# Earlier preparation of the first output tiles during attention, with the staging pools moved to the right side and the last layer's row buffers shifted

A Trainium2 kernel in Tile, reviewed for correctness before it was run.

## The reference

~~~python
import math
import jax, jax.numpy as jnp
from jax import lax
import numpy as np
D_MODEL = 1024
BATCH = 1
SEQ = 2048
DEPTH = 2
DEC_BATCH = 1
DEC_SEQ = 512
PAST_LEN = 128
MIX_WIDTH = D_MODEL
POOL_WIDTH = MIX_WIDTH // 2
ATTN_WIDTH = MIX_WIDTH - POOL_WIDTH
POOL_WINDOWS = (2, 4, 8, 16)
N_POOL_GROUPS = len(POOL_WINDOWS)
POOL_GROUP_DIM = POOL_WIDTH // N_POOL_GROUPS
DIFF_HEAD_DIM = 64
N_HEADS = ATTN_WIDTH // (2 * DIFF_HEAD_DIM)
V_HEAD_DIM = 2 * DIFF_HEAD_DIM
ROPE_THETA = 10000.0
Q_BLOCK = 128
NORM_EPS = 1e-6
SUBLN_EPS = 1e-5
IN_WIDTH = 2 * POOL_WIDTH + 4 * ATTN_WIDTH
SPLIT_POINTS = (POOL_WIDTH, 2 * POOL_WIDTH, 2 * POOL_WIDTH + ATTN_WIDTH,
                2 * POOL_WIDTH + 2 * ATTN_WIDTH, 2 * POOL_WIDTH + 3 * ATTN_WIDTH)
kernel_name = "hybrid_pool_diffattn_encoder"
def rms_norm(x, g, eps=NORM_EPS):
    xf = x.astype(jnp.float32)
    y = xf * lax.rsqrt(jnp.mean(xf * xf, axis=-1, keepdims=True) + eps)
    return (y * g.astype(jnp.float32)).astype(x.dtype)
def rope(x, S):
    dh = x.shape[-1]
    pos = jnp.arange(S, dtype=jnp.float32)
    inv_freq = ROPE_THETA ** (-jnp.arange(0, dh, 2, dtype=jnp.float32) / dh)
    ang = pos[:, None] * inv_freq[None, :]
    cos = jnp.concatenate([jnp.cos(ang), jnp.cos(ang)], -1)[None, :, None, None, :].astype(x.dtype)
    sin = jnp.concatenate([jnp.sin(ang), jnp.sin(ang)], -1)[None, :, None, None, :].astype(x.dtype)
    x1, x2 = jnp.split(x, 2, axis=-1)
    return x * cos + jnp.concatenate([-x2, x1], axis=-1) * sin
def multiscale_pool(u, pool_w, pool_scale):
    B, S, _ = u.shape
    uf = u.astype(jnp.float32).reshape(B, S, N_POOL_GROUPS, POOL_GROUP_DIM)
    cs = jnp.concatenate([jnp.zeros((B, 1, N_POOL_GROUPS, POOL_GROUP_DIM), jnp.float32),
                          jnp.cumsum(uf, axis=1)], axis=1)
    t = jnp.arange(S)
    means = []
    for g, w in enumerate(POOL_WINDOWS):
        lo = jnp.clip(t - w // 2, 0, S)
        hi = jnp.clip(t - w // 2 + w, 0, S)
        csg = cs[:, :, g]
        s = jnp.take(csg, hi, axis=1) - jnp.take(csg, lo, axis=1)
        means.append(s / (hi - lo).astype(jnp.float32)[None, :, None])
    diff = (jnp.stack(means, axis=2) - uf).astype(u.dtype)
    out = jnp.einsum('bsgc,gcd->bsgd', diff, pool_w).reshape(B, S, POOL_WIDTH)
    return out * pool_scale
def diff_attention(q, k, v, lam, subln_g, lambda_init):
    B, S, H, _, dh = q.shape
    nblk = S // Q_BLOCK
    qb = q.reshape(B, nblk, Q_BLOCK, H, 2, dh).transpose(1, 0, 2, 3, 4, 5)
    scale = dh ** -0.5
    def block(qblk):
        s = jnp.einsum('bqhcd,bkhcd->bhcqk', qblk, k,
                       preferred_element_type=jnp.float32) * scale
        p = jax.nn.softmax(s, axis=-1)
        a = p[:, :, 0] - lam * p[:, :, 1]
        return jnp.einsum('bhqk,bkhe->bqhe', a.astype(v.dtype), v)
    o = lax.map(block, qb)
    o = o.transpose(1, 0, 2, 3, 4).reshape(B, S, H, V_HEAD_DIM)
    o = rms_norm(o, subln_g, SUBLN_EPS) * (1.0 - lambda_init)
    return o.reshape(B, S, ATTN_WIDTH)
def layer(x, l, pre_g, w_in, pool_w, pool_scale, lq1, lk1, lq2, lk2, subln_g, w_out, post_g):
    B, S, _ = x.shape
    h = rms_norm(x, pre_g)
    proj = h @ w_in
    u, zp, q, k, v, za = jnp.split(proj, SPLIT_POINTS, axis=-1)
    pool_out = multiscale_pool(u, pool_w, pool_scale) * jax.nn.silu(zp)
    q = rope(q.reshape(B, S, N_HEADS, 2, DIFF_HEAD_DIM), S)
    k = rope(k.reshape(B, S, N_HEADS, 2, DIFF_HEAD_DIM), S)
    v = v.reshape(B, S, N_HEADS, V_HEAD_DIM)
    lambda_init = 0.8 - 0.6 * math.exp(-0.3 * l)
    lam = (jnp.exp(jnp.sum(lq1.astype(jnp.float32) * lk1.astype(jnp.float32)))
           - jnp.exp(jnp.sum(lq2.astype(jnp.float32) * lk2.astype(jnp.float32)))
           + lambda_init)
    attn_out = diff_attention(q, k, v, lam, subln_g, lambda_init) * jax.nn.silu(za)
    y = jnp.concatenate([pool_out, attn_out], axis=-1) @ w_out
    return x + rms_norm(y, post_g)
def trunk(x, pre_norm_g, w_in, pool_w, pool_scale, lambda_q1, lambda_k1,
          lambda_q2, lambda_k2, subln_g, w_out, post_norm_g):
    for l in range(DEPTH):
        x = layer(x, l, pre_norm_g[l], w_in[l], pool_w[l], pool_scale[l],
                  lambda_q1[l], lambda_k1[l], lambda_q2[l], lambda_k2[l],
                  subln_g[l], w_out[l], post_norm_g[l])
    return x
def setup_inputs(seed: int = 0) -> dict:
    key = jax.random.key(seed)
    ks = jax.random.split(key, 14)
    f32 = jnp.float32
    return {
        "x_prompt": jax.random.normal(ks[0], (BATCH, SEQ, D_MODEL), f32),
        "x_sample": jax.random.normal(ks[1], (DEC_BATCH, DEC_SEQ, D_MODEL), f32),
        "pre_norm_g": 1.0 + 0.02 * jax.random.normal(ks[2], (DEPTH, D_MODEL), f32),
        "w_in": jax.random.normal(ks[3], (DEPTH, D_MODEL, IN_WIDTH), f32) * D_MODEL ** -0.5,
        "pool_w": jax.random.normal(ks[4], (DEPTH, N_POOL_GROUPS, POOL_GROUP_DIM, POOL_GROUP_DIM), f32) * POOL_GROUP_DIM ** -0.5,
        "pool_scale": 1.0 + 0.02 * jax.random.normal(ks[5], (DEPTH, POOL_WIDTH), f32),
        "lambda_q1": 0.1 * jax.random.normal(ks[6], (DEPTH, DIFF_HEAD_DIM), f32),
        "lambda_k1": 0.1 * jax.random.normal(ks[7], (DEPTH, DIFF_HEAD_DIM), f32),
        "lambda_q2": 0.1 * jax.random.normal(ks[8], (DEPTH, DIFF_HEAD_DIM), f32),
        "lambda_k2": 0.1 * jax.random.normal(ks[9], (DEPTH, DIFF_HEAD_DIM), f32),
        "subln_g": 1.0 + 0.02 * jax.random.normal(ks[10], (DEPTH, V_HEAD_DIM), f32),
        "w_out": jax.random.normal(ks[11], (DEPTH, MIX_WIDTH, D_MODEL), f32) * MIX_WIDTH ** -0.5,
        "post_norm_g": 1.0 + 0.02 * jax.random.normal(ks[12], (DEPTH, D_MODEL), f32),
    }
def reference(x_prompt, x_sample, pre_norm_g, w_in, pool_w, pool_scale, lambda_q1, lambda_k1,
              lambda_q2, lambda_k2, subln_g, w_out, post_norm_g):
    y_prompt = trunk(x_prompt, pre_norm_g, w_in, pool_w, pool_scale, lambda_q1, lambda_k1,
                     lambda_q2, lambda_k2, subln_g, w_out, post_norm_g)
    y_sample = trunk(x_sample, pre_norm_g, w_in, pool_w, pool_scale, lambda_q1, lambda_k1,
                     lambda_q2, lambda_k2, subln_g, w_out, post_norm_g)
    return (y_prompt, y_sample)
_drawn_inputs = setup_inputs
def setup_inputs(seed=0):
    import zlib
    import numpy as np
    out = dict(_drawn_inputs(seed))
    spreads = {}
    factors = {'pool_scale': 3.444, 'lambda_q2': 2.851, 'subln_g': 3.72, 'post_norm_g': 2.752}
    for name, (base, spread) in spreads.items():
        noise = np.random.default_rng([zlib.crc32(name.encode()), seed]).standard_normal(out[name].shape)
        drawn = base * np.exp(spread * noise) if base else spread * noise
        out[name] = __import__('jax').numpy.asarray(drawn.astype(out[name].dtype))
    for name, factor in factors.items():
        out[name] = (out[name] * factor).astype(out[name].dtype)
    return out
~~~

## The kernel before

This version passed the check below.

Parts that the change does not touch are left out, as marked.

~~~python
import math
from contextlib import ExitStack
import numpy as np
import concourse.bass as bass
import concourse.tile as tile
from concourse import mybir
from concourse._compat import with_exitstack
from concourse.masks import make_identity
F32 = mybir.dt.float32
F32R = mybir.dt.float32r
BF16 = mybir.dt.bfloat16
AF = mybir.ActivationFunctionType
ALU = mybir.AluOpType
AX = mybir.AxisListType
PSUM = bass.MemoryType.PSUM
DRAM = bass.MemoryType.DRAM
P = 128
D = 1024
KT = D // P
DEPTH = 2
H = 4
DH = 64
GROUPS = 4
WINDOWS = (2, 4, 8, 16)
NORM_EPS = 1e-6
SUBLN_EPS = 1e-5
TB = 512
QB = 256
HALO = 8
FILL = 6
AGAIN = 2
RAW = 6
FAST = 1
SLOW = 3
LATER = 8
ONE = 2
PREP = 12
FIRST = 14
LAST = 10
WGAP = 3
LAGS = (1, 3, 3, 1, 4)
QUICK = (0, 1, 1, 0, 0)
EARLY = ("u", "zp")
COLS = {"u": 0, "zp": 512, "q": 1024, "k": 1536, "v": 2048, "za": 2560}
KINDS = ("u", "zp", "k", "v", "q", "za")
def f32(ap):
    return ap.bitcast(F32)
@with_exitstack
def trunk_kernel(ctx: ExitStack, tc: tile.TileContext, a, outs):
    nc = tc.nc
    streams = [
        dict(n="p", S=2048, x=a["x_prompt"], y=outs[0]),
        dict(n="s", S=512, x=a["x_sample"], y=outs[1]),
    ]
    const = ctx.enter_context(tc.tile_pool(name="const", bufs=1))
    small = ctx.enter_context(tc.tile_pool(name="small", bufs=8))
    dram = ctx.enter_context(tc.tile_pool(name="dram", bufs=1, space=DRAM))
    psum = ctx.enter_context(tc.tile_pool(name="psum", bufs=1, space=PSUM))
    BANKS = {"sc": 4, "tr": 2, "ot": 1, "mm": 1}
    taken = dict.fromkeys(BANKS, 0)
    def bank(tag):
        taken[tag] += 1
        return psum.tile([P, TB], F32, name=f"{tag}{taken[tag] % BANKS[tag]}")
    def sbuf(name, bufs, side="left"):
        return tc.tile_pool(name=name, bufs=bufs, side=side, reuse_waits="tile")
    ident = const.tile([P, P], F32, name="ident")
    make_identity(nc, ident)
    ones = const.tile([P, P], F32R, name="ones")
    onef = const.tile([P, 1], F32, name="onef")
    nc.vector.memset(onef, 1.0)
    nc.vector.tensor_copy(ones, onef.to_broadcast([P, P]))
    mhalf = const.tile([P, 8], F32, name="mhalf")
    nc.vector.memset(mhalf, -0.5)
    minus = const.tile([P, 1], F32, name="minus")
    nc.vector.memset(minus, -1.0)
    efix = const.tile([P, GROUPS, 2 * HALO], F32, name="efix")
    for st in streams:
        n, S = st["n"], st["S"]
        st["rstat"] = const.tile([P, S // P, H], F32, name=f"rstat_{n}")
        st["ks"] = [dram.tile([2, 2, 32, 2, 2, S], F32, name=f"ks_{n}{i}") for i in range(2)]
        st["qs"] = [dram.tile([2, 2, 32, 2, 2, S], F32, name=f"qs_{n}{i}") for i in range(2)]
        st["vs"] = [[dram.tile([P, S // P, P], F32, name=f"vs_{n}{h}{i}") for i in range(2)] for h in range(H)]
        st["gs"] = [dram.tile([P, S], F32, name=f"gs_{n}{h}") for h in range(H)]
        st["zs"] = [dram.tile([P, S], F32, name=f"zs_{n}{g}") for g in range(GROUPS)]
        st["us"] = [dram.tile([P, S], F32, name=f"us_{n}{g}") for g in range(GROUPS)]
        st["mp"] = dram.tile([P, GROUPS, 2, S], F32, name=f"mp_{n}")
        st["mh"] = dram.tile([P, H, S], F32, name=f"mh_{n}")
        st["xs"] = dram.tile([S, D], F32, name=f"xs_{n}")
        st["ys"] = dram.tile([S, D], F32, name=f"ys_{n}")
    pr, sa = streams
    def split(hi, lo, src, hi_eng, lo_eng):
        if hi_eng is nc.scalar:
            nc.scalar.activation(hi, src, AF.Copy)
        elif hi_eng is nc.gpsimd:
            nc.gpsimd.tensor_scalar(hi, src, 1.0, 0.0, op0=ALU.mult, op1=ALU.add)
        else:
            nc.vector.tensor_copy(hi, src)
        lo_eng.tensor_tensor(lo, src, f32(hi), op=ALU.subtract)
    def layer_consts(l, c, p):
        lam_init = 0.8 - 0.6 * math.exp(-0.3 * l)
        if l == 0:
            nc.sync.dma_start(efix, a["efix"])
        lt = p["t"].tile([P, 4 * P], F32, name="ra")[:, : 4 * DH].rearrange("p (i n) -> p i n", i=4)
        for i, k in enumerate(("lambda_q1", "lambda_k1", "lambda_q2", "lambda_k2")):
            nc.sync.dma_start(lt[:, i, :], a[k][l : l + 1, :].to_broadcast([P, DH]))
        prod = p["t"].tile([P, 4 * P], F32, name="rb")[:, : 2 * DH].rearrange("p (i n) -> p i n", i=2)
        nc.vector.tensor_tensor(prod, lt[:, 0::2, :], lt[:, 1::2, :], op=ALU.mult)
        dots = const.tile([P, 2], F32, name="dots")
        nc.vector.reduce_sum(dots, prod, axis=AX.X)
        ex = const.tile([P, 2], F32, name="ex")
        nc.scalar.activation(ex, dots, AF.Exp)
        nlam = const.tile([P, 1], F32, name="nlam")
# ... lines 113 to 115 left out
        sg = const.tile([P, 1], F32, name="sg")
# ... lines 117 to 119 left out
        psc = const.tile([P, GROUPS], F32, name="psc")
# ... lines 121 to 123 left out
        pwr = p["t"].tile([P, GROUPS * P], F32, name="t1").rearrange("p (g n) -> p g n", g=GROUPS)
        nc.sync.dma_start(pwr, a["pool_w"][l].rearrange("g c d -> c g d"))
        c["pwh"] = const.tile([P, GROUPS, P], F32R, name="pwh")
        c["pwl"] = const.tile([P, GROUPS, P], F32R, name="pwl")
        split(c["pwh"], c["pwl"], pwr, nc.gpsimd, nc.gpsimd)
    def norm_block(l, c, st, tb, ht, xp, hts, early, free=lambda: True, more=None, slow=0):
        src = st["x"] if l == 0 else st["xs"]
        xs, rss = [], []
        def load(t):
            x = (more if t < 3 else xp).tile([P, D], F32, name="xt")
# ... lines 134 to 138 left out
        def stat(t):
            junk = xp.tile([P, D], BF16, name="junk", bufs=1)
            ss = small.tile([P, 1], F32, name="ss")
            nc.scalar.activation(junk, xs[t], AF.Square, accum_out=ss)
            nc.vector.tensor_scalar(ss, ss, 1.0 / D, NORM_EPS, op0=ALU.mult, op1=ALU.add)
            rs = small.tile([P, 1], F32, name="rs")
# ... lines 145 to 157 left out
        def begin():
            hts[st["n"], tb] = hi, lo, cs = [
                ht().tile([P, n, TB], d, name=name) for name, n, d in (("hth", KT, F32R), ("htl", KT, F32R), ("cs", 2, F32))
# ... lines 161 to 194 left out
    def load_raw(l, job, half, p):
        raw = p["wr"].tile([P, 4, 256], F32, name="wr")
        nc.sync.dma_start(raw, a["w_in"][l, 2 * KINDS.index(job[0]) + job[1], :, 4 * half : 4 * half + 4, :])
        return raw
    def load_w(raw, p, hi_eng, lo_eng, later=None):
        wh = p["w"].tile([P, 4, 256], F32R, name="wh")
        wl = p["w"].tile([P, 4, 256], F32R, name="wl")
# ... lines 202 to 206 left out
    def project(st, tb, kind, pair, w, ht, p, tag, halfway):
        hh, hl, cs = ht
        sl = slice(tb * TB, (tb + 1) * TB)
        if kind == "v":
            for t2 in range(2):
# ... lines 212 to 221 left out
                def store(ps=ps, t0=tb * 4 + 2 * t2):
                    r = p["t"].tile([P, TB], F32, name="ra")
                    nc.scalar.activation(r, ps, AF.Copy)
                    yield
                    hl2 = p["t"].tile([P, 2, TB], F32R, name="hl")
# ... lines 227 to 247 left out
    def evacuate(st, sl, kind, pair, sub, ps, cs, raws, p):
        h = 2 * pair + sub
        if kind == "u":
            o = p["t"].tile([P, TB], F32, name="ra")
# ... lines 252 to 254 left out
        if kind in ("za", "zp"):
            th = p["t"].tile([P, TB], F32, name="rb")
            nc.scalar.activation(th, ps, AF.Tanh, scale=0.5)
            o = p["t"].tile([P, TB], F32, name="ra")
# ... lines 259 to 264 left out
        r = p["t"].tile([P, TB], F32, name="ra" if sub == 0 else "rb")
# ... lines 266 to 271 left out
        for x, (r1, r2, op) in enumerate(((raws[0], raws[1], ALU.subtract), (raws[1], raws[0], ALU.add))):
            t1 = p["t"].tile([P, TB], F32, name="t1")
            t2 = p["t"].tile([P, TB], F32, name="t2")
# ... lines 275 to 279 left out
            hl2 = p["t"].tile([P, 2, TB], F32R, name="hl")
# ... lines 281 to 283 left out
            yield
    def stream(l, jobs, nxt, hts, p, hook, later):
        def load(j, raw):
            if j == 1:
                return load_w(raw, p, nc.scalar, nc.vector, later)
# ... lines 289 to 303 left out
    def pool_block(c, st, tb, u_p, t_p, tag):
        S = st["S"]
        for g, w in enumerate(WINDOWS):
            u = u_p.tile([P, TB + 2 * HALO], F32, name="u", bufs=1)
# ... lines 308 to 314 left out
            z = u_p.tile([P, TB], F32, name="z", bufs=1)
            nc.sync.dma_start(z, st["zs"][g][:, tb * TB : (tb + 1) * TB])
            j0, cur, step = HALO - w // 2, u, 1
            while step < w:
                n = TB + w - 2 * step
                nx = u_p.tile([P, TB + 2 * HALO], F32, name="sum")
# ... lines 321 to 331 left out
            df = u_p.tile([P, TB], F32, name="df", bufs=1)
            nc.vector.scalar_tensor_tensor(df, cur[:, j0 : j0 + TB], 1.0 / w, u[:, HALO : HALO + TB], op0=ALU.mult, op1=ALU.subtract)
            yield
            d = u_p.tile([P, 2, TB], F32R, name="dhl", bufs=1)
# ... lines 336 to 342 left out
            mx = u_p.tile([P, TB], F32, name="df", bufs=1)
            nc.vector.scalar_tensor_tensor(mx, ps, c["psc"][:, g : g + 1], z, op0=ALU.mult, op1=ALU.mult)
            yield
            hl = t_p.tile([P, 2, TB], F32R, name="hl")
            split(hl[:, 0], hl[:, 1], mx, nc.scalar, nc.vector)
            nc.sync.dma_start(st["mp"][:, g, :, tb * TB : (tb + 1) * TB], f32(hl))
    def attention(c, p, po, fill):
        EH = 2 * TB
        def load_head(st, h):
            S = st["S"]
            n = min(S, EH)
            if n < EH:
                k = po["kv"].tile([P, 2, TB], F32R, name="k")
# ... lines 356 to 358 left out
                v = po["kv"].tile([P, 2, S // P, P], F32R, name="v")
# ... lines 360 to 365 left out
            for m in range(2):
                for c0 in range(0, S, n):
                    t = p["k"].tile([P, EH], F32R, name="ks")
# ... lines 369 to 372 left out
            for c0 in range(0, S, n):
                for i in range(2):
                    t = p["v"].tile([P, 8, P], F32R, name="v")
# ... lines 376 to 378 left out
        def load_q(st, h, qb):
            q = p["q"].tile([P, 2, 2, QB], F32R, name="q")
# ... lines 381 to 392 left out
        def peak(s, ch):
            if s["nch"] == 1:
                s["nm"] = small.tile([P, 1], F32, name="nm")
                nc.vector.tensor_reduce(s["nm"], s["ps"][ch], axis=AX.X, op=ALU.max, negate=True)
                return
            if ch == 0:
                s["mx"] = small.tile([P, 4], F32, name="mx")
            nc.vector.reduce_max(s["mx"][:, ch : ch + 1], s["ps"][ch], axis=AX.X)
            if ch == s["nch"] - 1:
                s["nm"] = small.tile([P, 1], F32, name="nm")
                nc.vector.tensor_reduce(s["nm"], s["mx"][:, : s["nch"]], axis=AX.X, op=ALU.max, negate=True)
        def expo(s, ch):
            m = s["m"]
            if ch == 0 and m == 0:
                s["b"]["z"][s["qt"]] = small.tile([P, 2, 4], F32, name="zc", bufs=16)
            if s["nch"] == 1:
                if s["qt"] == 0:
                    s["b"][f"e{m}"] = p[f"e{m}"].tile([P, EH], F32, name=f"e{m}")
                s["e"].append(s["b"][f"e{m}"][:, s["qt"] * TB : (s["qt"] + 1) * TB])
            elif ch % 2 == 0:
                s["e"].append(p[f"e{m}"].tile([P, EH], F32, name=f"e{m}"))
            dst = s["e"][ch // 2][:, ch % 2 * TB : (ch % 2 + 1) * TB]
            nc.scalar.activation(dst, s["ps"][ch], AF.Exp, bias=s["nm"], accum_out=s["b"]["z"][s["qt"]][:, m, ch : ch + 1])
        def combine(b, qt):
# ... lines 417 to 419 left out
            r1 = small.tile([P, 1], F32, name="r1")
            nco = small.tile([P, 1], F32, name="nco")
# ... lines 422 to 430 left out
        def flip(b, unit):
# ... lines 432 to 437 left out
            hi = p["at"].tile([P, 2, QB], F32R, name="ath")
            lo = p["at"].tile([P, 2, QB], F32R, name="atl")
# ... lines 440 to 454 left out
        def finish(b):
            st, h, qb, ot = b["st"], b["h"], b["qb"], b["ot"]
            qs = slice(qb * QB, (qb + 1) * QB)
            sq = p["o"].tile([P, QB], F32, name="sq")
            nc.scalar.activation(sq, ot[:, :QB], AF.Square)
            mt = p["o"].tile([P, QB], F32, name="mt")
            nc.vector.scalar_tensor_tensor(mt, ot[:, :QB], c["sg"], b["g"], op0=ALU.mult, op1=ALU.mult)
            nc.sync.dma_start(st["mh"][:, h, qs], mt)
            yield
            yield
            shl = p["o"].tile([P, 2, QB], F32R, name="shl", bufs=2)
            split(shl[:, 0], shl[:, 1], sq, nc.scalar, nc.vector)
            closing.append((b, sq, shl))
        def squares(b, sq, shl):
            ps = bank("tr")
            for i in range(2):
                nc.tensor.matmul(ps[:, :QB], lhsT=ones, rhs=shl[:, i], start=i == 0, stop=i == 1)
            return b, sq, ps
        def scales(b, sq, ps):
            st, h, qb = b["st"], b["h"], b["qb"]
            sums = sq.rearrange("p (i n) -> p i n", i=2)
            wide = ident.unsqueeze(1).to_broadcast([P, 2, P])
            nc.vector.tensor_tensor(sums, ps[:, :QB].rearrange("p (i n) -> p i n", i=2), wide, op=ALU.mult)
            v = small.tile([P, 2], F32, name="v")
            nc.vector.reduce_sum(v, sums, axis=AX.X)
            yield
            e2 = small.tile([P, 2], F32, name="e2")
            nc.gpsimd.tensor_scalar(v, v, 1.0 / P, 0.0, op0=ALU.mult, op1=ALU.add)
            for qt in range(2):
                z0 = b["z"][qt][:, 0, 0:1]
                nc.gpsimd.tensor_scalar(e2[:, qt : qt + 1], z0, z0, SUBLN_EPS, op0=ALU.mult, op1=ALU.mult)
            nc.gpsimd.tensor_tensor(v, v, e2, op=ALU.add)
            nc.gpsimd.tensor_tensor(st["rstat"][:, 2 * qb : 2 * qb + 2, h], v, mhalf[:, :2], op=ALU.pow)
        def block(st, h, qb, ks, vs, q=None):
            nch = st["S"] // TB
            b = dict(st=st, h=h, qb=qb, ks=ks, vs=vs, q=q or load_q(st, h, qb), sets=[])
            b["z"] = [None, None]
            b["g"] = p["o"].tile([P, QB], F32, name="g", bufs=2)
            nc.sync.dma_start(b["g"], st["gs"][h][:, qb * QB : (qb + 1) * QB])
            for qt in range(2):
                for m in range(2):
                    b["sets"].append(dict(b=b, qt=qt, m=m, nch=nch, ps=[], e=[]))
            jobs = [(s, ch) for s in b["sets"] for ch in range(nch)]
            for i in range(0, len(jobs), 4):
                yield jobs[i : i + 4]
        def blocks():
            nq, ns = pr["S"] // QB, sa["S"] // QB
            ahead = None
            for h in range(H):
                kv = load_head(pr, h)
                for qb in range(nq):
                    yield from block(pr, h, qb, *kv[:2], kv[2] if qb == 0 else None)
                    if h == H - 1:
                        n = qb
                        if qb == nq - 1:
                            fill.last()
                        if qb == 0:
                            fill.all()
                            ahead = load_head(sa, 0)
                        if n % ns == 0:
                            skv = ahead
                        yield from block(sa, n // ns, n % ns, *skv)
                        if n % ns == 0 and n // ns + 1 < H:
                            ahead = load_head(sa, n // ns + 1)
        units, flipped, done, closing, summing = [], [], [], [], []
        pend, later = [], []
        src = blocks()
        nxt = next(src)
        live = [0, 0]
        step, scaling, finishing, left = 0, [], [], []
        while True:
            need = [sum(s["m"] == m and ch % 2 == 0 and (s["nch"] > 1 or s["qt"] == 0) for s, ch in nxt) for m in range(2)]
            jobs = nxt if live[0] + need[0] <= 8 and live[1] + need[1] <= 3 else []
            if not (nxt or pend or later or units or flipped or finishing or scaling or summing):
                return left
            def turn():
                if units:
# ... lines 532 to 537 left out
                    return t
            before = list(flipped)
            flipped.clear()
            early = late = None
            for g in scaling:
                next(g)
            for j in range(4):
                if j < len(jobs):
                    score(*jobs[j])
                if j < len(pend):
                    expo(*pend[j])
                if j < len(jobs):
                    peak(*jobs[j])
                if j == 0:
                    early = turn()
            late = turn()
            for u in before:
                values(*u)
            fill.empty()
            if nxt or pend:
                for g in scaling:
                    next(g, None)
            else:
                left += scaling
            if early:
                flip_split(early[2])
            for g in finishing:
                next(g, None)
            finishing = [finish(b) for b in done]
            done.clear()
            fill.follow()
            for g in finishing:
                next(g)
# ... lines 571 to 601 left out
    def load_rows(l, k, pool):
        raw = pool.tile([P, D], F32, name="wor")
        nc.sync.dma_start(raw, a["w_out"][l, k * P : (k + 1) * P, :])
        return raw
    def load_wout(l, p, wo, ks, raws, pools):
        for k in ks:
            raw = raws.pop(0)
            wp = p["wop" if k < GROUPS else "woa"]
            wo["h", k] = wp.tile([P, D], F32R, name=f"woh{k}")
            wo["l", k] = wp.tile([P, D], F32R, name=f"wol{k}")
            if k < GROUPS:
                split(wo["h", k], wo["l", k], raw, nc.scalar, nc.vector)
            else:
                for ns in halves:
                    for _ in range(WGAP):
                        yield
                    split(wo["h", k][:, ns], wo["l", k][:, ns], raw[:, ns], nc.scalar, nc.gpsimd)
            if k + 2 < KT:
                raws.append(load_rows(l, k + 2, pools[k % 2]))
            if k < GROUPS:
                yield
    def pool_products(ps, wo, mix, ts, ns):
        for g in range(GROUPS):
            for i, (m, w) in enumerate(terms):
                nc.tensor.matmul(ps, lhsT=mix[:, g, m, ts], rhs=wo[w, g][:, ns], start=g + i == 0, stop=g == GROUPS - 1 and i == 2)
                if (g, i) != (GROUPS - 1, 2):
                    yield
    def load_mix(st, t0, n, pool):
        mix = pool.tile([P, GROUPS, 2, n], F32R, name="mixp")
        src = st["mp"][:, :, :, t0 : t0 + n].rearrange("p k i n -> p (k i) n")
        nc.sync.dma_start(f32(mix).rearrange("p k i n -> p (k i) n"), src)
        return mix
    def pooled_outputs(wo, p):
        todo = [(st, t) for st in streams for t in range(st["S"] // P)]
        mixes = []
        for i in range(len(todo)):
            for st, t in todo[len(mixes) : i + 2]:
                mixes.append(load_mix(st, t * P, P, p["mixp"]))
            st, t = todo[i]
            for nh, ns in enumerate(halves):
                ps = bank("mm")
                yield from pool_products(ps, wo, mixes[i], slice(0, P), ns)
                def store(ps=ps, st=st, t=t, ns=ns):
                    o = p["yo"].tile([P, TB], F32, name="yo")
# ... lines 646 to 651 left out
    def drop(q):
        if q and next(q[0], q) is q:
            q.pop(0)
    def each(q):
        q[:] = [g for g in q if next(g, q) is not q]
    def spread(ps, st, t):
        for h in range(H):
            wide = st["rstat"][:, t, h : h + 1].to_broadcast([P, P])
            nc.tensor.transpose(ps[:, h * P : (h + 1) * P], wide, ident)
    def rescale(ps, src, m, hl):
        nc.vector.tensor_tensor(m, ps.rearrange("p (h n) -> p h n", h=H), src, op=ALU.mult)
        split(hl[:, 0], hl[:, 1], m, nc.scalar, nc.gpsimd)
    def head_products(ps, hl, wo, ns):
        todo = [(hl[:, m, h, :], wo[w, GROUPS + h]) for h in range(H) for m, w in terms]
        for i, (lhsT, w) in enumerate(todo):
            nc.tensor.matmul(ps, lhsT=lhsT, rhs=w[:, ns], start=i == 0, stop=i == len(todo) - 1)
            yield i
    def phase3(l, wo, scaling, pairs, early, kept, es, nxt):
        y_p = es.enter_context(sbuf("y", 6))
        mixed = ExitStack()
        d_p = mixed.enter_context(sbuf("d", 3))
        m_p = mixed.enter_context(sbuf("m", 3))
        gpost = y_p.tile([P, D], F32, name="gpost", bufs=1)
        nc.sync.dma_start(gpost, a["post_norm_g"][l : l + 1, :].to_broadcast([P, D]))
        order = [(st, t) for st in streams for t in range(st["S"] // P)]
        tiles = []
        def load(st, t):
            s = dict(st=st, t=t, y=y_p.tile([P, D], F32, name="y"))
            nc.sync.dma_start(s["y"], st["ys"][t * P : (t + 1) * P, :])
            t0 = t // 2 * 2 * P
            key = st["n"], t0
            if key not in pairs:
                pairs[key] = d_p.tile([P, H, 2 * P], F32, name="mixh")
                nc.sync.dma_start(pairs[key], st["mh"][:, :, t0 : t0 + 2 * P])
            s["h"] = pairs[key][:, :, t % 2 * P : (t % 2 + 1) * P]
            tiles.append(s)
        def scale(s):
            if (s["st"]["n"], s["t"]) in early:
                return
            ps = bank("tr")
            spread(ps, s["st"], s["t"])
            yield
            s["hl"] = m_p.tile([P, 2, H, P], F32R, name="hl")
            rescale(ps, s["h"], m_p.tile([P, H, P], F32, name="mixs"), s["hl"])
            yield
        def products(s):
            done = early.get((s["st"]["n"], s["t"]))
            for nh, ns in enumerate(halves):
                if done:
                    ps = done[nh]
                else:
                    ps = bank("sc")
                    for i in head_products(ps, s["hl"], wo, ns):
                        if i % 3 == 2:
                            yield
                nc.vector.tensor_tensor(s["y"][:, ns], ps, s["y"][:, ns], op=ALU.add)
                if fast(s):
                    posts.append(post_half(s, ns))
                    next(posts[-1])
            if not fast(s):
                posts.append(post(s["st"], s["t"], s))
        def fast(s):
            return not nxt and len(tiles) == len(order) and any(s is x for x in tiles[-FAST:])
        def post_half(s, ns):
            st, t, y = s["st"], s["t"], s["y"]
            if ns.start == 0:
                s["sy"] = small.tile([P, 2], F32, name="sy2")
            junk = y_p.tile([P, D], BF16, name="junk", bufs=1)
# ... lines 720 to 722 left out
            if ns.start:
                ss = small.tile([P, 1], F32, name="sy")
                nc.gpsimd.tensor_tensor(ss, s["sy"][:, 0:1], s["sy"][:, 1:2], op=ALU.add)
                nc.gpsimd.tensor_scalar(ss, ss, 1.0 / D, NORM_EPS, op0=ALU.mult, op1=ALU.add)
                rs = small.tile([P, 1], F32, name="ry")
                nc.gpsimd.tensor_tensor(rs, ss, mhalf[:, :1], op=ALU.pow)
                for ns in halves:
                    nc.vector.scalar_tensor_tensor(y[:, ns], y[:, ns], rs, s["x"][:, ns], op0=ALU.mult, op1=ALU.add)
                    nc.sync.dma_start(st["y"][t * P : (t + 1) * P, ns], y[:, ns])
        def post(st, t, s):
# ... lines 733 to 735 left out
            y = s["y"]
            lags = LAGS if nxt or len(tiles) < len(order) or s is not tiles[-2] else QUICK
            yield from pause(lags[0])
            junk = y_p.tile([P, D], BF16, name="junk", bufs=1)
            ss = small.tile([P, 1], F32, name="sy")
            nc.scalar.activation(junk, y, AF.Square, accum_out=ss)
            yield from pause(lags[1])
            nc.gpsimd.tensor_scalar(ss, ss, 1.0 / D, NORM_EPS, op0=ALU.mult, op1=ALU.add)
            rs = small.tile([P, 1], F32, name="ry")
            nc.gpsimd.tensor_tensor(rs, ss, mhalf[:, :1], op=ALU.pow)
            yield from pause(lags[2])
            nc.vector.scalar_tensor_tensor(y, y, rs, gpost, op0=ALU.mult, op1=ALU.mult)
            yield from pause(lags[3])
            nc.gpsimd.tensor_tensor(y, y, s["x"], op=ALU.add)
            yield from pause(lags[4])
            dst = st["y"] if l == DEPTH - 1 else st["xs"]
            (nc.scalar if lags is LAGS else nc.sync).dma_start(dst[t * P : (t + 1) * P, :], y)
        posts = []
        for x in order[:3]:
            load(*x)
        for g in scaling:
            next(g, None)
        scaling = []
        for s in tiles[:3]:
            for _ in scale(s):
                pass
        for n in range(len(order)):
            if n + 3 < len(order):
                load(*order[n + 3])
            s = tiles[n]
            s["x"] = y_p.tile([P, D], F32, name="xr", bufs=2)
            nc.sync.dma_start(s["x"], (s["st"]["x"] if l == 0 else s["st"]["xs"])[s["t"] * P : (s["t"] + 1) * P, :])
            if 3 <= n + 2 < len(order):
                scaling.append(scale(tiles[n + 2]))
            if n == 2:
                kept.close()
            for _ in products(tiles[n]):
                each(posts)
                drop(scaling)
                if nxt and n >= PREP:
                    nxt.prepare()
        mixed.close()
        return posts
    def open_pools(es, side, **spec):
        return {k: es.enter_context(sbuf(f"{k}_{side}", b, side)) for k, b in spec.items()}
    ORDERED = {mybir.EngineType.PE, mybir.EngineType.Activation, mybir.EngineType.DVE, mybir.EngineType.Pool}
    class Layer:
        def __init__(self, l):
            self.l = l
            self.base, self.extra, self.first = ExitStack(), ExitStack(), ExitStack()
            self.p = open_pools(self.base, "left", x=2, hta=1)
            self.more = self.extra.enter_context(sbuf("more", 3))
            self.c = {"gpre": self.more.tile([P, D], F32, name="gpre", bufs=1)}
            w0 = self.first.enter_context(sbuf("w0", 2))
            self.hts, self.norms, self.waiting, self.unused, self.w0 = {}, [], set(), set(), []
            two = [(pr, 2), (pr, 3)]
            jobs = [(kind, pair, [(pr, 0), (pr, 1)], "sc") for kind in KINDS for pair in range(2)]
            jobs[0][2].pop()
            jobs.insert(AGAIN, (*jobs[0][:2], [(pr, 1)], "sc"))
            self.n1 = len(jobs)
            jobs += [(kind, pair, two + [(sa, 0)] if kind in EARLY else two, "sc") for kind in KINDS for pair in range(2)]
            self.n2 = len(jobs)
            jobs += [(kind, pair, [(sa, 0)], "mm") for kind in KINDS if kind not in EARLY for pair in range(2)]
            self.jobs = jobs
            self.unused.add("hta")
            self.norm(pr, 0, "hta", 2 if l else 0, SLOW)
            self.steps = self.begin(dict(w=w0, wr=w0))
        def begin(self, pw):
            def load(half):
# ... lines 805 to 809 left out
            if self.l == 0:
                drop(self.norms)
                raws = [load(0), load(1)]
                for raw in raws:
                    yield from steps(8)
                    self.w0.append(load_w(raw, pw, nc.gpsimd, nc.gpsimd))
            else:
                for half in range(2):
                    yield from steps(RAW)
                    raw = load(half)
                    yield from steps(14 - RAW)
                    self.w0.append(load_w(raw, pw, nc.scalar, nc.vector))
            while True:
                yield from steps(1)
        def prepare(self):
            next(self.steps)
        def norm(self, st, tb, ht, early, slow=0):
            def run():
                yield from norm_block(
                    self.l, self.c, st, tb, lambda: self.p[ht], self.p["x"], self.hts, early, lambda: ht in self.unused, self.more, slow
                )
                self.waiting.discard((st["n"], tb))
            self.waiting.add((st["n"], tb))
            self.norms.append(run())
        def run(self, posts, before):
            l, c, p, jobs, n1, n2 = self.l, self.c, self.p, self.jobs, self.n1, self.n2
            norms, unused = self.norms, self.unused
            tails, pooling, later = [], [], []
            right, inner, outer = ExitStack(), ExitStack(), ExitStack()
            p.update(open_pools(right, "right", w=3, wr=2, ht=1))
# ... lines 840 to 888 left out
            while ended[0] < n2:
                advance()
            for q in (norms, pooling, tails):
                while q:
                    drop(q)
            outer.close()
            inner.close()
            self.base.close()
            p.update(open_pools(right, "right", t=1))
            left, aux, kept, weights = ExitStack(), ExitStack(), ExitStack(), ExitStack()
            pairs = {}
            pa = open_pools(left, "left", e0=8, v=4, at=2, o=2, q=2, k=5, e1=3, raw=1)
            po, wo, fresh = {}, {}, []
            raws = []
            tails, slow = [], []
            def empty():
                while later:
                    later.pop(0)()
                while fresh:
                    while len(tails) > 1 or tails and tails[0][1] < 4:
                        follow()
                    t = fresh.pop()
                    if next(t, t) is not t:
                        tails.append([t, 0])
            def follow():
                if slow and ("l", GROUPS - 1) in wo:
                    drop(slow)
                if tails:
                    tails[0][1] += 1
                    if next(tails[0][0], tails) is tails:
                        tails.pop(0)
            def fill(n):
                if not raws and not po:
                    raws.append(load_rows(l, 0, pa["raw"]))
                if not products or po and ("l", GROUPS - 1) not in wo:
                    return
                for _ in range(n):
                    t = next(products[0], products)
                    while t is True:
                        t = next(products[0], products)
                    if t is products:
                        if not (fresh or tails):
                            products.pop()
                            if not po:
                                output_weights()
                        return
                    if t is not None:
                        fresh.append(t)
                        break
            def fill_all():
                while not po:
                    empty()
                    fill(6)
                    empty()
                    while tails and not po:
                        follow()
            def output_weights():
                right.close()
                po.update(open_pools(weights, "right", woa=1))
                po.update(open_pools(kept, "right", wor=1))
                po.update(open_pools(aux, "right", wop=1, yo=2, mixp=2, kv=1))
                rows = pa["raw"], po["wor"]
                raws.append(load_rows(l, 1, po["wor"]))
                tails.append([load_wout(l, po, wo, range(GROUPS), raws, rows), 0])
                slow.append(load_wout(l, po, wo, range(GROUPS, KT), raws, rows))
                products.append(pooled_outputs(wo, po))
            products = [products]
            def mix_ahead():
                while slow:
                    drop(slow)
                t = po["wor"].tile([P, D], F32, name="wor")
                pairs["p", 0] = t.rearrange("p (h n) -> p h n", h=H)
                nc.sync.dma_start(pairs["p", 0], pr["mh"][:, :, : 2 * P])
            def first_outputs():
                split_tiles = []
                for t in range(2):
                    ps = bank("tr")
                    spread(ps, pr, t)
                    yield
                    m = po["yo"].tile([P, TB], F32, name="yo").rearrange("p (h n) -> p h n", h=H)
                    hl = po["mixp"].tile([P, 2, H, P], F32R, name="mixp")
                    rescale(ps, pairs["p", 0][:, :, t * P : (t + 1) * P], m, hl)
                    split_tiles.append(hl)
                    yield
                for t, hl in enumerate(split_tiles):
                    early["p", t] = []
                    for ns in halves:
                        ps = bank("sc")
                        early["p", t].append(ps)
                        for i, _ in enumerate(head_products(ps, hl, wo, ns)):
                            yield
            early, first = {}, first_outputs()
            def fill_first(n):
                for _ in range(n):
                    next(first, None)
            fill.empty, fill.follow, fill.all, fill.last, fill.first = empty, follow, fill_all, mix_ahead, fill_first
            scaling = attention(c, pa, po, fill)
            empty()
            for t in products[0] if products else ():
                if t is not None and t is not True:
                    fresh.append(t)
                    empty()
            while tails or fresh or slow:
                empty()
                follow()
            for _ in first:
                pass
            left.close()
            aux.close()
            nxt = Layer(l + 1) if l + 1 < DEPTH else None
            before = ExitStack()
            posts = phase3(l, wo, scaling, pairs, early, kept, before, nxt)
            weights.close()
            if nxt:
                nxt.run(posts, before)
            else:
                while posts:
                    each(posts)
                before.close()
    with tc.manual_schedule(engines=ORDERED):
        Layer(0).run([], ExitStack())
def rope_table(S):
    pos = np.arange(S, dtype=np.float32)
    inv = np.float32(10000.0) ** (-np.arange(0, DH, 2, dtype=np.float32) / np.float32(DH))
    ang = (pos[:, None] * inv[None, :]).astype(np.float32).astype(np.float64)
    t = np.stack([np.cos(ang).T, np.sin(ang).T], axis=1).astype(np.float32)
    return np.tile(np.repeat(t, 2, axis=0), (2, 1, 1))
# ... lines 1016 to 1025 left out
def edge_table():
    t = np.ones((P, GROUPS, 2 * HALO), np.float32)
    for g, w in enumerate(WINDOWS):
        for i in range(w // 2):
            t[:, g, i] = np.float32(w) / np.float32(i + w // 2)
# ... lines 1031 to 1033 left out
_INS = [
# ... lines 1035 to 1037 left out
def kernel(**inputs):
    import concourse.bacc as _bacc
    import concourse.tile as _tile
    from concourse.bass_utils import run_bass_kernel_spmd as _run
    nc = _bacc.Bacc("TRN2", target_bir_lowering=False, num_devices=1)
    arrays, args = {}, {}
    def add(name, arr):
        arr = np.ascontiguousarray(arr)
        arrays[f"in_{name}"] = arr
        args[name] = nc.dram_tensor(f"in_{name}", arr.shape, mybir.dt.from_np(arr.dtype), kind="ExternalInput").ap()
# ... lines 1048 to 1056 left out
    outs = [
        nc.dram_tensor(f"out_{n}", (s, D), F32, kind="ExternalOutput").ap() for n, s in (("p", 2048), ("s", 512))
# ... lines 1059 to 1064 left out
~~~

## The change

The change overlaps the end of attention with the start of the output projection. The per-head scaling of the first prompt tile is started around the last sample block. Three tiles are prepared, and two multiplied, before phase 3 begins. The `d` and `m` pools move to the right side, into the space of the pooled-output weights once those are finished, and the sample K/V pool moves to a stack that outlives them. In the last layer a pad places the `y` pool over attention buffers that fall free early.

~~~diff
--- before.py
+++ after.py
@@ -36,8 +36,9 @@
 ONE = 2
 PREP = 12
 FIRST = 14
 LAST = 10
+PAD = 18 * 1024
 WGAP = 3
 LAGS = (1, 3, 3, 1, 4)
 QUICK = (0, 1, 1, 0, 0)
 EARLY = ("u", "zp")
@@ -512,9 +513,13 @@
                             fill.all()
                             ahead = load_head(sa, 0)
                         if n % ns == 0:
                             skv = ahead
+                        if qb == nq - 1:
+                            fill.first(1)
                         yield from block(sa, n // ns, n % ns, *skv)
+                        if qb == nq - 1:
+                            fill.first(1)
                         if n % ns == 0 and n // ns + 1 < H:
                             ahead = load_head(sa, n // ns + 1)
         units, flipped, done, closing, summing = [], [], [], [], []
         pend, later = [], []
@@ -657,27 +662,27 @@
     def spread(ps, st, t):
         for h in range(H):
             wide = st["rstat"][:, t, h : h + 1].to_broadcast([P, P])
             nc.tensor.transpose(ps[:, h * P : (h + 1) * P], wide, ident)
-    def rescale(ps, src, m, hl):
+    def rescale(ps, src, m, hl, lo_eng):
         nc.vector.tensor_tensor(m, ps.rearrange("p (h n) -> p h n", h=H), src, op=ALU.mult)
-        split(hl[:, 0], hl[:, 1], m, nc.scalar, nc.gpsimd)
+        split(hl[:, 0], hl[:, 1], m, nc.scalar, lo_eng)
     def head_products(ps, hl, wo, ns):
         todo = [(hl[:, m, h, :], wo[w, GROUPS + h]) for h in range(H) for m, w in terms]
         for i, (lhsT, w) in enumerate(todo):
             nc.tensor.matmul(ps, lhsT=lhsT, rhs=w[:, ns], start=i == 0, stop=i == len(todo) - 1)
             yield i
-    def phase3(l, wo, scaling, pairs, early, kept, es, nxt):
+    def phase3(l, wo, scaling, pairs, early, ready, ph, mixed, kept, es, nxt):
+        if not nxt:
+            es.enter_context(sbuf("pad", 1)).tile([P, PAD], F32, name="pad")
         y_p = es.enter_context(sbuf("y", 6))
-        mixed = ExitStack()
-        d_p = mixed.enter_context(sbuf("d", 3))
-        m_p = mixed.enter_context(sbuf("m", 3))
+        d_p, m_p = ph["d"], ph["m"]
         gpost = y_p.tile([P, D], F32, name="gpost", bufs=1)
         nc.sync.dma_start(gpost, a["post_norm_g"][l : l + 1, :].to_broadcast([P, D]))
         order = [(st, t) for st in streams for t in range(st["S"] // P)]
         tiles = []
         def load(st, t):
-            s = dict(st=st, t=t, y=y_p.tile([P, D], F32, name="y"))
+            s = dict(st=st, t=t, hl=ready.get((st["n"], t)), y=y_p.tile([P, D], F32, name="y"))
             nc.sync.dma_start(s["y"], st["ys"][t * P : (t + 1) * P, :])
             t0 = t // 2 * 2 * P
             key = st["n"], t0
             if key not in pairs:
@@ -685,15 +690,15 @@
                 nc.sync.dma_start(pairs[key], st["mh"][:, :, t0 : t0 + 2 * P])
             s["h"] = pairs[key][:, :, t % 2 * P : (t % 2 + 1) * P]
             tiles.append(s)
         def scale(s):
-            if (s["st"]["n"], s["t"]) in early:
+            if s["hl"] is not None:
                 return
-            ps = bank("tr")
+            ps = bank("mm")
             spread(ps, s["st"], s["t"])
             yield
             s["hl"] = m_p.tile([P, 2, H, P], F32R, name="hl")
-            rescale(ps, s["h"], m_p.tile([P, H, P], F32, name="mixs"), s["hl"])
+            rescale(ps, s["h"], m_p.tile([P, H, P], F32, name="mixs"), s["hl"], nc.gpsimd)
             yield
         def products(s):
             done = early.get((s["st"]["n"], s["t"]))
             for nh, ns in enumerate(halves):
@@ -755,27 +760,26 @@
             load(*x)
         for g in scaling:
             next(g, None)
         scaling = []
-        for s in tiles[:3]:
+        for s in tiles[:2]:
             for _ in scale(s):
                 pass
         for n in range(len(order)):
             if n + 3 < len(order):
                 load(*order[n + 3])
             s = tiles[n]
             s["x"] = y_p.tile([P, D], F32, name="xr", bufs=2)
             nc.sync.dma_start(s["x"], (s["st"]["x"] if l == 0 else s["st"]["xs"])[s["t"] * P : (s["t"] + 1) * P, :])
-            if 3 <= n + 2 < len(order):
+            if n + 2 < len(order):
                 scaling.append(scale(tiles[n + 2]))
-            if n == 2:
-                kept.close()
             for _ in products(tiles[n]):
                 each(posts)
                 drop(scaling)
                 if nxt and n >= PREP:
                     nxt.prepare()
         mixed.close()
+        kept.close()
         return posts
     def open_pools(es, side, **spec):
         return {k: es.enter_context(sbuf(f"{k}_{side}", b, side)) for k, b in spec.items()}
     ORDERED = {mybir.EngineType.PE, mybir.EngineType.Activation, mybir.EngineType.DVE, mybir.EngineType.Pool}
@@ -944,10 +948,10 @@
                         follow()
             def output_weights():
                 right.close()
                 po.update(open_pools(weights, "right", woa=1))
-                po.update(open_pools(kept, "right", wor=1))
-                po.update(open_pools(aux, "right", wop=1, yo=2, mixp=2, kv=1))
+                po.update(open_pools(kept, "right", wor=1, kv=1))
+                po.update(open_pools(aux, "right", wop=1, yo=2, mixp=2))
                 rows = pa["raw"], po["wor"]
                 raws.append(load_rows(l, 1, po["wor"]))
                 tails.append([load_wout(l, po, wo, range(GROUPS), raws, rows), 0])
                 slow.append(load_wout(l, po, wo, range(GROUPS, KT), raws, rows))
@@ -959,27 +963,36 @@
                 t = po["wor"].tile([P, D], F32, name="wor")
                 pairs["p", 0] = t.rearrange("p (h n) -> p h n", h=H)
                 nc.sync.dma_start(pairs["p", 0], pr["mh"][:, :, : 2 * P])
             def first_outputs():
-                split_tiles = []
-                for t in range(2):
+                def prepare(t, m, hl):
                     ps = bank("tr")
                     spread(ps, pr, t)
                     yield
-                    m = po["yo"].tile([P, TB], F32, name="yo").rearrange("p (h n) -> p h n", h=H)
-                    hl = po["mixp"].tile([P, 2, H, P], F32R, name="mixp")
-                    rescale(ps, pairs["p", 0][:, :, t * P : (t + 1) * P], m, hl)
-                    split_tiles.append(hl)
+                    rescale(ps, pairs["p", t // 2 * 2 * P][:, :, t % 2 * P : (t % 2 + 1) * P], m, hl, nc.vector)
+                    ready["p", t] = hl
                     yield
-                for t, hl in enumerate(split_tiles):
+                def multiply(t):
                     early["p", t] = []
                     for ns in halves:
                         ps = bank("sc")
                         early["p", t].append(ps)
-                        for i, _ in enumerate(head_products(ps, hl, wo, ns)):
+                        for _ in head_products(ps, ready["p", t], wo, ns):
                             yield
-            early, first = {}, first_outputs()
+                m = po["yo"].tile([P, TB], F32, name="yo").rearrange("p (h n) -> p h n", h=H)
+                yield from prepare(0, m, pa["raw"].tile([P, 2, H, P], F32R, name="wor"))
+                aux.close()
+                ph["d"] = mixed.enter_context(sbuf("d", 3, "right"))
+                ph["m"] = mixed.enter_context(sbuf("m", 3, "right"))
+                pairs["p", 2 * P] = ph["d"].tile([P, H, 2 * P], F32, name="mixh")
+                nc.sync.dma_start(pairs["p", 2 * P], pr["mh"][:, :, 2 * P : 4 * P])
+                for t in range(2):
+                    yield from prepare(t + 1, ph["m"].tile([P, H, P], F32, name="mixs"), ph["m"].tile([P, 2, H, P], F32R, name="hl"))
+                    yield from multiply(t)
+            early, ready, ph, mixed, first = {}, {}, {}, ExitStack(), first_outputs()
             def fill_first(n):
+                if n > 2 and (products or tails or fresh):
+                    return
                 for _ in range(n):
                     next(first, None)
             fill.empty, fill.follow, fill.all, fill.last, fill.first = empty, follow, fill_all, mix_ahead, fill_first
             scaling = attention(c, pa, po, fill)
@@ -993,12 +1006,11 @@
                 follow()
             for _ in first:
                 pass
             left.close()
-            aux.close()
             nxt = Layer(l + 1) if l + 1 < DEPTH else None
             before = ExitStack()
-            posts = phase3(l, wo, scaling, pairs, early, kept, before, nxt)
+            posts = phase3(l, wo, scaling, pairs, early, ready, ph, mixed, kept, before, nxt)
             weights.close()
             if nxt:
                 nxt.run(posts, before)
             else:
~~~

## The check

The check is the build for the chip, then a run in the instruction-level simulator with its race detector on. The run must end, and the outputs must be finite and agree with the reference within bounds. The ways it can end:

A. it passes
B. a data race: two accesses to the same memory (SBUF, PSUM or DRAM) that nothing orders, a PSUM bank conflict among them
C. a semaphore race: a wait that different increments can meet, or an increment or clear that is not ordered with a wait and can change what the wait sees
D. deadlock or hang: instructions wait on each other for ever, whether the build finds the cycle, the simulator stops, or the run times out
E. NaN or inf turns up in an output or on the way
F. wrong values: finite, but they differ from the reference by more than the check allows
G. a read of memory that was never written or still holds another tile's data, or an access out of bounds
H. the build refuses the kernel: no space, an operand or instruction that the hardware rules do not allow, or a check of the builder such as low-precision accumulation
I. the chip stops the program with an error

## The review, before the run

**PSUM `tr` banks, the least trusted place.** `BANKS` gives `tr` two banks, used in rotation by name. Step one of `first_outputs` does `ps = bank("tr")` and `spread`. Step two does `rescale`, the only reader. The two new `fill.first(1)` calls put these on either side of `yield from block(sa, ...)`. A sample block has `nch == 1`, so it yields one group of four jobs. At least one whole loop step therefore lies between spread and rescale.

That step runs `early = turn()` and `late = turn()`. The bodies of `turn` and `flip` are hidden, but a 512-column flip likely takes a `tr` bank.

- A prompt block has 8 flip units over 4 steps and a sample block has 2 over 1 step, so most steady-state steps flip twice.
- If spread holds tr_a, the early flip gets tr_b and the late flip needs tr_a again.
- tr_a is released only by the DVE multiply in `rescale`, which is emitted at the following `next(src)`, in the hidden tail of the step.

PE and DVE are both in `ORDERED`. On PE, `values(*u)` follows the late flip. On DVE, `mt` in `finish` reads `ot` and is emitted before the step's tail, hence before `rescale`.

With `e1=3` and the `live` limits, combining must follow the exponentials at once. Flips of prompt block 6 then fill the four steps before this one. Its last `values` falls in this step, so `mt` does too.

The cycle is: late flip waits for rescale, rescale sits behind `mt` on DVE, `mt` waits for `values`, and `values` sits behind the late flip on PE. If the late `flip_split` also precedes `next(src)`, its DVE half closes the same cycle. A squares bank taken after spread makes it worse, because the early flip then needs tr_a.

The old code made spread and rescale adjacent steps of one generator, normally run by one larger `fill.first(n)`. The later pairs are steps 3/4 and 29/30. With calls of 10 steps each pair stays inside one call.

**SBUF space.** Attention takes about 110 KiB left and 88 KiB right, as before.

- Layer 0's phase 3 now holds x/hta/more/w0 at 86 and `y` at 38 on the left.
- On the right it holds woa 32, wor+kv 12 and d+m 30.
- The total is 198 KiB, equal to attention's, plus about 9 KiB of constants. The Trainium skill's SBUF page gives about 208 KiB usable, so it fits narrowly unless hidden tags add more.
- In the last layer, pad 72 + 38 + 74 = 184 KiB fits.
- The pad tile is never written. It only sizes its pool, which is a small builder risk.

**Pool lifetimes.** The right stack is weights, kept, aux, and later mixed in aux's place. Closing order is mixed, kept, weights, which is LIFO. `aux.close()` is step three. The two single-step calls stop before it, and larger calls return while `products or tails or fresh`. `kv` now lives in `kept`, so sample attention keeps its K/V. `d`+`m` (30 KiB) fit within aux's 44 KiB.

**Slots.** The `raw` "wor" slot is 4 KiB for both shapes, and `mix_ahead` drains `slow` first. `m` from `yo` gets its slot at its first write. The three `hl` slots are safe: tile 4 reuses tile 1's after `multiply(1)`, and tile 5 reuses tile 2's after its products.

**Phase 3 order.** Tiles 0 and 1 yield nothing. Tile 2's eight yields therefore drop scale(2), scale(3) and scale(4) in time, and `hl` of tile 3 is ready at n=3. The single `mm` bank is free of pooled products by then.

**Indices and numerics.** `pairs["p", t // 2 * 2 * P]` gives keys 0, 0 and 256, all loaded. Moving `lo` to DVE leaves the arithmetic unchanged. The `rstat` and `mh` rows used come from query blocks 0 and 1, long finished.

**Races.** Tile orders all reuse. No raw semaphores are touched.

Chances: A 31%, B 2%, C 1%, D 50%, E 1%, F 3%, G 3%, H 8%, I 1%.

Forecast: D.

## The result

The version deadlocked.

~~~text
DeadlockException: Deadlock detected!
Tile sg_17819 (needed by I-17820, InstDMACopy from kernel.py::118) is waiting for a slot of tag 'sg' (without tag= or offset=, a tile's tag is its name) of pool 'const' (bufs=1); all of that tag's slots are held by sg_637.
Tile g_15584 (needed by I-15585, InstDMACopy from kernel.py::494) is waiting for a slot of tag 'g' (without tag= or offset=, a tile's tag is its name) of pool 'o_left' (bufs=2); all of that tag's slots are held by g_15168, g_15495.
Tile tr1_15953 (needed by I-15954, InstMatmult from kernel.py::438) is waiting for a slot of tag 'tr1' (without tag= or offset=, a tile's tag is its name) of pool 'psum' (bufs=1); all of that tag's slots are held by tr1_15910.
If the tiles on a line above must be live at the same time, raise bufs= for their tag or give some of them another tag.
  line 1072, in kernel: with _tile.TileContext(nc) as tc:
~~~

## The repair

A later version passed the same check. Against the failing version:

~~~diff
--- before.py
+++ after.py
@@ -511,20 +511,18 @@
                             fill.last()
                         if qb == 0:
                             fill.all()
                             ahead = load_head(sa, 0)
                         if n % ns == 0:
                             skv = ahead
                         if qb == nq - 1:
                             fill.first(1)
                         yield from block(sa, n // ns, n % ns, *skv)
-                        if qb == nq - 1:
-                            fill.first(1)
                         if n % ns == 0 and n // ns + 1 < H:
                             ahead = load_head(sa, n // ns + 1)
         units, flipped, done, closing, summing = [], [], [], [], []
         pend, later = [], []
         src = blocks()
         nxt = next(src)
         live = [0, 0]
         step, scaling, finishing, left = 0, [], [], []
         while True:
@@ -961,19 +959,18 @@
                 while slow:
                     drop(slow)
                 t = po["wor"].tile([P, D], F32, name="wor")
                 pairs["p", 0] = t.rearrange("p (h n) -> p h n", h=H)
                 nc.sync.dma_start(pairs["p", 0], pr["mh"][:, :, : 2 * P])
             def first_outputs():
                 def prepare(t, m, hl):
                     ps = bank("tr")
                     spread(ps, pr, t)
-                    yield
                     rescale(ps, pairs["p", t // 2 * 2 * P][:, :, t % 2 * P : (t % 2 + 1) * P], m, hl, nc.vector)
                     ready["p", t] = hl
                     yield
                 def multiply(t):
                     early["p", t] = []
                     for ns in halves:
                         ps = bank("sc")
                         early["p", t].append(ps)
                         for _ in head_products(ps, ready["p", t], wo, ns):
~~~

## Which parts matter

Each of these was run through the same check:

- only the part of the repair at lines 520 to 521 (from `if qb == nq - 1:`) of the failing version: deadlocked, as before
- only the part of the repair at lines 970 to 970 (from `yield`) of the failing version: was refused by the build ("AssertionError: assertion failed: !self.released /   line 997, in run: scaling = attention(c, pa, po, fill) /   line 561, in attention: fill.empty()")

## Why

**The fault.** `prepare` in `first_outputs` takes a transpose bank, fills it, and yields before the only read of it:

`ps = bank("tr")`, `spread(ps, pr, t)`, `yield`, `rescale(...)`.

The yield existed in the old generator as well, and that version passed. What is new is the pair of `fill.first(1)` calls around `yield from block(sa, n // ns, n % ns, *skv)` at `qb == nq - 1`. The first call stops at the yield. The second, which would emit `rescale`, comes only when `blocks()` is resumed after the sample block's group of jobs. At least one whole attention step is emitted in between, while the bank stays held.

**Code order.** `bank` alternates `tr0` and `tr1`, and each name has one slot. The waiter is `tr1_15953`, needed by a matmult at line 438. The change adds one line above that point, so this is the last left-out line of `flip`, just before `hi = p["at"].tile`. The holder is `tr1_15910`. It has the same name and a lower number, and tiles of one name are first written in code order, so the waiter is the next `tr1` request after it and exactly one other `tr` request lies between the two.

The message does not print the holder's line. That it is the bank filled by `spread` is inferred from the code and the repair. In code order: the spread's transposes, then a flip on the other bank or a `squares`, then the waiting flip, then `rescale`.

**The cycle.** PE and DVE are in `ORDERED`, so each keeps code order.
- The flip's transpose on PE waits for `tr1`.
- `tr1` is freed by the DVE multiply in `rescale`.
- That multiply stands behind the DVE work of the steps between.
- Some of that work needs PE work at or behind the waiting flip: the split of the flip's own result, or `mt` in `finish`, which reads the product of `values`.

**The other two lines.** A `g` tile is freed once `mt` has read `b["g"]`. Both slots are still held, so a reader of each holder was never placed, and `mt` is the only reader printed. That fits a DVE stuck before or at them. `sg` has one slot, and `mt` reads `c["sg"]`; the second `sg` belongs to layer 1, so it waits for layer 0's attention to end. More `g` or `sg` buffers would not free `tr1`. More `tr` banks are not available, since `BANKS` adds up to 4 + 2 + 1 + 1 = 8, all of PSUM's banks.

**The repair.** Removing the `yield` is the cure, as the code reads. `rescale` then directly follows `spread` in code order, and the bank's release no longer stands behind work that needs a later flip.

Removing the second `fill.first(1)` does not break the cycle. That part alone deadlocked as before, because the yield still separated the two halves and a still later call had to emit `rescale`.

It is needed all the same. Without the yield, `prepare(0, ...)` is one step, and a second single step runs on into `aux.close()`. The guard `if n > 2 and (products or tails or fresh)` does not stop a call with n = 1. The pooled-output `store` takes `p["yo"]` tiles from a pool in `aux`, and `fill.empty()` starts such stores. That fits the refusal `!self.released` under `fill.empty()` when only the yield was removed. Only the two edits together passed.

The `PAD` tile, the moved pools and the `lo_eng` argument are untouched by the repair.

**Not settled.** `turn`, most of `flip` and the end of the attention loop are left out. So it is open whether the early or the late flip waits, which DVE instruction closes the cycle first, and which blocks own the listed `g` tiles. The run with only the yield removed was refused, so it does not show by itself that the cycle is gone.

## On a chip

The build stops, so no program reaches a chip. The same order forced onto the engines should hang: by the Trainium skill's PSUM page, VectorE's queue is strict FIFO and matmuls start and complete in program order, so neither side could pass its wait. This is reasoned from that page and the code; no chip run is shown.

## The review in hindsight

The review was right in letter and place. The deciding step was: "If spread holds tr_a, the early flip gets tr_b and the late flip needs tr_a again." It was joined to the remark that `rescale` is emitted only at the following `next(src)`. The tool's third `Tile` line fits that picture: a matmult in `flip` waits for `tr1`, held by an earlier `tr1` tile. The unplaced `mt` behind the `g` line fits its chain through `finish`.

It also noted that `aux.close()` is step three and that "The two single-step calls stop before it". That count fits the refusal when only the yield was removed.

The count of two flips per step and the choice of the late flip rested on lines that are left out; the message does not settle either. The review flagged `turn` and `flip` as hidden, so this is no real flaw. It did not foresee the `g` and `sg` lines, which are consequences.

## What to carry to other kernels

When a generator's steps are called from new places, check each yield that lies between filling a scarce slot and the read that frees it. List every request for that slot and every ordered instruction that now falls in the gap. Emit the freeing read before any later request for the same slot that earlier work on the reading engine needs, whether for its result or for an instruction queued behind it. When a yield is removed, recount the steps of every caller, because a fixed-step call may now run on into a pool's close.
